# A change to a kernel

A Trainium2 kernel in Tile. Each change is traced through the code before it is run; then its result is given, and at the end why.

## The inputs

From the reference program:

~~~python
D_MODEL = 1024
BATCH = 1
SEQ = 512
DEPTH = 1
D_MIX = D_MODEL
D_ATTN = D_MIX // 2
D_LRU = D_MIX - D_ATTN
HEAD_DIM = 64
N_ATTN_HEADS = D_ATTN // HEAD_DIM
N_LRU_BLOCKS = 8
LRU_BLOCK = D_LRU // N_LRU_BLOCKS
CONV_WIDTH = 4
RG_C = 8.0
MOBA_BLOCK = 256
MOBA_TOPK = 3
Q_CHUNK = 32
D_IN = 4 * D_ATTN + 2 * D_LRU
EPS = 1e-6
kernel_name = "hybrid_moba_rglru_adaln"
_drawn_inputs = setup_inputs
def setup_inputs(seed: int = 0) -> dict:
    key = jax.random.key(seed)
    ks = jax.random.split(key, 20)
    f32 = jnp.float32
    L = DEPTH
    nrm = lambda k, shape, s: jax.random.normal(k, shape, f32) * s
    u = jax.random.uniform(ks[13], (L, D_LRU), f32, 0.9, 0.999)
    a0 = u ** (1.0 / RG_C)
    return {
        "x": jax.random.normal(ks[0], (BATCH, SEQ, D_MODEL), f32),
        "c": jax.random.normal(ks[1], (BATCH, D_MODEL), f32),
        "norm_w": 1.0 + nrm(ks[2], (L, D_MODEL), 0.05),
        "ada_w": nrm(ks[3], (L, D_MODEL, 3 * D_MODEL), D_MODEL ** -0.5),
        "ada_b": nrm(ks[4], (L, 3 * D_MODEL), 0.01),
        "w_in": nrm(ks[5], (L, D_MODEL, D_IN), D_MODEL ** -0.5),
        "conv_w": nrm(ks[6], (L, CONV_WIDTH, D_LRU), CONV_WIDTH ** -0.5),
        "conv_b": nrm(ks[7], (L, D_LRU), 0.01),
        "rg_a_w": nrm(ks[8], (L, N_LRU_BLOCKS, LRU_BLOCK, LRU_BLOCK), LRU_BLOCK ** -0.5),
        "rg_a_b": nrm(ks[9], (L, D_LRU), 0.01),
        "rg_x_w": nrm(ks[10], (L, N_LRU_BLOCKS, LRU_BLOCK, LRU_BLOCK), LRU_BLOCK ** -0.5),
        "rg_x_b": nrm(ks[11], (L, D_LRU), 0.01),
        "rg_lambda": jnp.log(a0) - jnp.log1p(-a0),
        "attn_out_norm_w": 1.0 + nrm(ks[14], (L, D_ATTN), 0.05),
        "lru_out_norm_w": 1.0 + nrm(ks[15], (L, D_LRU), 0.05),
        "w_out": nrm(ks[16], (L, D_MIX, D_MODEL), D_MIX ** -0.5),
        "final_norm_w": 1.0 + nrm(ks[17], (D_MODEL,), 0.05),
    }
def setup_inputs(seed=0):
    import zlib
    import numpy as np
    out = dict(_drawn_inputs(seed))
    spreads = {}
    factors = {'ada_b': 4.631,
     'conv_b': 8.0,
     'rg_a_b': 59.939,
     'rg_x_b': 23.333,
     'attn_out_norm_w': 3.379,
     'lru_out_norm_w': 3.894}
    for name, (base, spread) in spreads.items():
        noise = np.random.default_rng([zlib.crc32(name.encode()), seed]).standard_normal(out[name].shape)
        drawn = base * np.exp(spread * noise) if base else spread * noise
        out[name] = __import__('jax').numpy.asarray(drawn.astype(out[name].dtype))
    for name, factor in factors.items():
        out[name] = (out[name] * factor).astype(out[name].dtype)
    return out
~~~

## The kernel

This version passes the check below.

~~~python
from contextlib import ExitStack
import numpy as np
import concourse.bass as bass
import concourse.tile as tile
from concourse import mybir
from concourse._compat import with_exitstack
from concourse.masks import make_identity
F32 = mybir.dt.float32
F32R = mybir.dt.float32r
AF = mybir.ActivationFunctionType
OP = mybir.AluOpType
AX = mybir.AxisListType
P = 128
S = 512
D = 1024
KT = D // P
NT = S // P
HD = 64
EPS = 1e-6
NEG = -3e38
FIRST = [8, 9, 10, 11, 0, 4, 16]
REST = [17, 18, 19, 1, 5, 12, 20, 21, 13, 22, 23, 2, 6, 14, 3, 7, 15]
_V = [("c", 8), ("nw", 8), ("bsh", 8), ("bsc", 8), ("cw", 16), ("cb", 4), ("ba", 4), ("bx", 4),
      ("lam", 4), ("wa", 4), ("wl", 4)]
VOFF, NV = {}, 0
for _n, _w in _V:
    VOFF[_n] = (NV, NV + _w)
    NV += _w
@with_exitstack
def hybrid_kernel(ctx, tc, x, vecs, ada_ss, ada_g, bgate, w1, wt, gw, w_out, fnw, out):
    nc = tc.nc
    V, A, G, T = nc.vector, nc.scalar, nc.gpsimd, nc.tensor
    nosync = mybir.DependencyInfo(mybir.DependencyClass.NoSync, mybir.DependencyReason.DATA)
    cp = ctx.enter_context(tc.tile_pool(name="cp", bufs=1))
    sb = ctx.enter_context(tc.tile_pool(name="sb", bufs=2))
    pp = ctx.enter_context(tc.tile_pool(name="pp", bufs=2, space=bass.MemoryType.PSUM))
    ph = ctx.enter_context(ExitStack())
    late = {"pool": ph.enter_context(tc.tile_pool(name="first", bufs=2))}
    LATE = ("ada", "p0", "p1", "p2", "p3", "zs", "t0h", "t0l", "t1h", "t1l", "t2h", "t2l", "t3")
    BUFS = {"raw": 3, "wh": 3, "wl": 3, "ada": 7, "h": 8, "qk": 6, "zs": 2, "p0": 2, "p1": 2, "p2": 2, "p3": 2, "p8": 5, "junk": 1, "tmp": 4,
            "t0h": 2, "t0l": 2, "t1h": 2, "t1l": 2, "t2h": 2, "t2l": 2, "t3": 2}
    cnt = [0]
    def st(shape, tag, dt=F32):
        cnt[0] += 1
        return (late["pool"] if tag in LATE else sb).tile(shape, dt, tag=tag, bufs=BUFS[tag], name=f"{tag}_{cnt[0]}")
    def ps(tag, shape=(P, S)):
        cnt[0] += 1
        return pp.tile(list(shape), F32, tag=tag, bufs=2, name=f"ps_{tag}_{cnt[0]}")
    def const(shape, name, dt=F32):
        return cp.tile(shape, dt, tag=name, name=name)
    runs = {"set": None, "now": [], "before": []}
    def act(o, i, f, group=None, **kw):
        ins = A.activation(o, i, f, **kw)
        if group is not None:
            if runs["set"] != group:
                if runs["now"]:
                    runs["before"] = runs["now"]
                runs["set"], runs["now"] = group, []
            for b in runs["before"]:
                tc.add_manual_dep(ins.ins, b.ins.name, nosync, reason="activation table")
            runs["now"].append(ins)
        return ins
    def f32(ap):
        return ap.bitcast(F32)
    def sub_lo(eng, o, full, hi):
        eng.tensor_tensor(o, full, f32(hi), op=OP.subtract)
    vec = const([P, NV], "vec")
    nc.sync.dma_start(vec, vecs)
    def vc(name, i=None, n=1):
        a, b = VOFF[name]
        return vec[:, a:b] if i is None else vec[:, a + i:a + i + n]
    ident = const([P, P], "ident")
    make_identity(nc, ident)
    ones = const([P, P], "ones")
    G.memset(ones, 1.0)
    eps = const([P, 1], "eps")
    G.memset(eps, EPS)
    mhalf = const([P, NT], "mhalf")
    G.memset(mhalf, -0.5)
    DW = 512
    dist = const([P, DW], "dist")
    G.iota(dist, pattern=[[8, DW]], base=-8 * 384, channel_multiplier=-8, allow_small_or_imprecise_dtypes=True)
    G.affine_select(dist, dist, pattern=[[-1, DW]], base=384, channel_multiplier=1,
                    compare_op=OP.is_ge, fill=NEG)
    sc = const([P, KT], "sc")
    act(sc, vc("c"), AF.Sigmoid, "sigmoid")
    V.tensor_tensor(sc, sc, vc("c"), op=OP.mult)
    mb = const([P, KT, 2], "mb")
    V.tensor_copy(mb[:, :, 0], vc("bsh"))
    V.scalar_tensor_tensor(mb[:, :, 1], vc("bsc"), 1.0, vc("nw"), op0=OP.add, op1=OP.mult)
    whalf = const([P, 2, 4], "whalf")
    V.tensor_scalar(whalf[:, 0], vc("wa"), 0.5, None, op0=OP.mult)
    V.tensor_scalar(whalf[:, 1], vc("wl"), 0.5, None, op0=OP.mult)
    ada_t = {}
    def load_ada(j):
        ada_t[j] = []
        for h in range(2):
            t = st([P, 4, 2 * P], "ada")
            nc.sync.dma_start(t, ada_ss[j, h])
            ada_t[j].append(t)
    w1raw = {}
    def load_w1(k):
        w1raw[k] = st([P, 7 * P], "raw")
        nc.sync.dma_start(w1raw[k], w1[k])
    xs = []
    for t in range(NT):
        xt = st([P, D], "qk")
        nc.sync.dma_start(xt, x[t * P:(t + 1) * P])
        xs.append(xt)
    load_ada(0)
    load_w1(0)
    load_ada(1)
    load_w1(1)
    load_ada(2)
    load_w1(2)
    xT = [st([P, 4, S], "p8") for _ in range(2)]
    ss = const([P, NT], "ss")
    act(ss[:, 0:1], eps, AF.Sqrt, "sqrt")
    warm = ps("pt", (P, NT, P))
    for i in range(32):
        T.transpose(warm[:, i % NT], ident, ident)
    for t in range(NT):
        junk = st([P, D], "wl")
        act(junk, xs[t], AF.Square, accum_out=ss[:, t:t + 1])
        act(ss[:, t:t + 1], ss[:, t:t + 1], AF.Sqrt, "sqrt", scale=1.0 / D, bias=eps)
        V.reciprocal(ss[:, t:t + 1], ss[:, t:t + 1])
        V.tensor_scalar(xs[t], xs[t], ss[:, t:t + 1], None, op0=OP.mult)
        for h in range(2):
            b = ps(("acc", "pv", "s", "pt")[t], (P, 4, P))
            for i in range(4):
                T.transpose(b[:, i], xs[t][:, (4 * h + i) * P:(4 * h + i + 1) * P], ident)
            dst = xT[h][:, :, t * P:(t + 1) * P]
            if h == 0:
                act(dst, b, AF.Copy)
            else:
                V.tensor_copy(dst, b)
    hh, hl = {}, {}
    hiT = [st([P, 2, S], "h", F32R) for _ in range(4)]
    loT = [st([P, 2, S], "h", F32R) for _ in range(4)]
    AB = const([P, KT, 2], "AB")
    pv4 = [ps("acc"), ps("acc"), ps("pv"), ps("pv")]
    pq0, pk0, pxl0 = ps("s"), ps("s"), ps("pt")
    def modulate(j):
        acc = st([P, 2, 2 * P], "tmp")
        for k in range(KT):
            src = ada_t[j][k // 4][:, k % 4]
            o = acc[:, k % 2]
            if k < 2:
                V.tensor_scalar(o, src, sc[:, k:k + 1], None, op0=OP.mult)
            else:
                V.scalar_tensor_tensor(o, src, sc[:, k:k + 1], o, op0=OP.mult, op1=OP.add)
        pa = ps("pt", (P, 2, 2, P))
        for i in range(2):
            for k in range(2):
                T.transpose(pa[:, i, k], acc[:, k, i * P:(i + 1) * P], ident)
        mod = AB[:, j]
        junk = st([P, 2, P], "junk")
        act(junk, pa[:, 0], AF.Copy, accum_out=mod[:, 0:1])
        act(junk, pa[:, 1], AF.Identity, scale=vc("nw", j), accum_out=mod[:, 1:2])
        V.tensor_tensor(mod, mod, mb[:, j], op=OP.add)
        hf = st([P, S], "tmp")
        act(hf, xT[j // 4][:, j % 4], AF.Identity, scale=mod[:, 1:2], bias=mod[:, 0:1])
        hh[j], hl[j] = hiT[j // 2][:, j % 2], loT[j // 2][:, j % 2]
        act(hh[j], hf, AF.Copy)
        sub_lo(V, hl[j], hf, hh[j])
    def first(j):
        wh = st([P, 7 * P], "wh", F32R)
        wl = st([P, 7 * P], "wl", F32R)
        act(wh, w1raw[j], AF.Copy)
        sub_lo(G, wl, w1raw[j], wh)
        for a_, b_ in ((hh, wh), (hl, wh), (hh, wl)):
            s0 = j == 0 and b_ is wh and a_ is hh
            s1_ = j == KT - 1 and b_ is wl
            for n, pt_ in enumerate((pq0, pk0, pxl0)):
                T.matmul(pt_, b_[:, (4 + n) * P:(5 + n) * P], a_[j], start=s0, stop=s1_)
            for t in range(NT):
                T.matmul(pv4[t], a_[j][:, t * P:(t + 1) * P], b_[:, :4 * P], start=s0, stop=s1_)
    modulate(0)
    for j in range(KT):
        if 2 <= j < KT - 1:
            load_ada(j + 1)
            load_w1(j + 1)
        if j + 1 < KT:
            modulate(j + 1)
        first(j)
    lam = vc("lam")
    sp = const([P, 8, 4], "sp")
    ab, m, e, d2, s1, s2, pol, csp = (sp[:, i] for i in range(8))
    V.scalar_tensor_tensor(ab, lam, -1.0, lam, op0=OP.mult, op1=OP.max)
    tc.keep_in_program_order(act(e, ab, AF.Exp, "exp", scale=-1.0))
    V.tensor_scalar(m, lam, -1.0, 0.0, op0=OP.mult, op1=OP.max)
    V.tensor_scalar(d2, e, 2.0, None, op0=OP.add)
    V.reciprocal(d2, d2)
    V.tensor_tensor(s1, e, d2, op=OP.mult)
    V.tensor_tensor(s2, s1, s1, op=OP.mult)
    V.tensor_scalar(pol, s2, 2.0 / 15, 2.0 / 13, op0=OP.mult, op1=OP.add)
    for n in (11, 9, 7, 5, 3, 1):
        V.tensor_tensor(pol, pol, s2, op=OP.mult)
        V.tensor_scalar(pol, pol, 2.0 / n, None, op0=OP.add)
    V.tensor_tensor(pol, pol, s1, op=OP.mult)
    V.tensor_tensor(csp, m, pol, op=OP.add)
    V.tensor_scalar(csp, csp, 8.0, None, op0=OP.mult)
    nsp = const([P, 2, 4], "nsp")
    V.tensor_scalar(nsp[:, 0], csp, -1.0, None, op0=OP.mult)
    V.tensor_scalar(nsp[:, 1], csp, -2.0, None, op0=OP.mult)
    ph.close()
    late["pool"] = ctx.enter_context(tc.tile_pool(name="later", bufs=2))
    chunks = {}
    def load_chunk(i):
        r = st([P, KT, P], "raw")
        nc.sync.dma_start(r, wt[i])
        h_ = st([P, KT, P], "wh", F32R)
        l_ = st([P, KT, P], "wl", F32R)
        act(h_, r, AF.Copy)
        sub_lo(V if i % 2 else G, l_, r, h_)
        chunks[i] = (h_, l_)
    nxt = [0]
    def ahead(i):
        while nxt[0] < len(REST) and nxt[0] <= i:
            load_chunk(nxt[0])
            nxt[0] += 1
    def project(n, tag="acc"):
        i = REST.index(n)
        ahead(i + 2)
        h_, l_ = chunks.pop(i)
        o = ps(tag)
        for k in range(KT):
            T.matmul(o, h_[:, k], hh[k], start=k == 0, stop=False)
            T.matmul(o, h_[:, k], hl[k], start=False, stop=False)
            T.matmul(o, l_[:, k], hh[k], start=False, stop=k == KT - 1)
        return o
    vh = [const([P, S], f"vh{t}", F32R) for t in range(3)]
    vl = [const([P, S], f"vl{t}", F32R) for t in range(3)]
    v3 = const([P, S], "v3")
    lsum = const([P, 8, NT], "lsum")
    mneg = const([P, 8, NT], "mneg")
    def evac_v():
        for t in range(3):
            act(vh[t], pv4[t], AF.Copy)
            sub_lo(V, vl[t], pv4[t], vh[t])
        act(v3, pv4[3], AF.Copy)
    def evac_qk(p, pq, pk):
        q = st([P, 2, S], "qk", F32R)
        k1 = st([P, 2, S], "qk", F32R)
        k2 = st([P, 2, S], "qk", F32R)
        r = (slice(0, HD), slice(HD, P))
        for i in range(2):
            sl = 2.0 ** (2 * p + i + 1)
            act(q[r[i], i], pq[r[i]], AF.Copy, scale=sl)
            V.scalar_tensor_tensor(q[r[1 - i], i], pq[r[i]], sl, f32(q[r[i], i]), op0=OP.mult, op1=OP.subtract)
        for i in range(2):
            act(k1[r[i], i], pk[r[i]], AF.Copy)
            V.tensor_tensor(k1[r[1 - i], i], pk[r[i]], f32(k1[r[i], i]), op=OP.subtract)
        for i in range(2):
            act(k2[r[1 - i], i], pk[r[i]], AF.Copy)
            V.tensor_tensor(k2[r[i], i], pk[r[i]], f32(k1[r[i], i]), op=OP.subtract)
        return q, k1, k2
    def head_scores(hd, qk):
        p, i = divmod(hd, 2)
        q, k1, k2 = qk
        slope = 2.0 ** -(hd + 1)
        res = []
        for t in range(NT):
            w = (t + 1) * P
            wm = max(w, 2 * P)
            b = ps("s")
            T.matmul(b[:, :wm], q[:, i, t * P:(t + 1) * P], k1[:, i, :wm], start=True, stop=False)
            T.matmul(b[:, :wm], q[:, i, t * P:(t + 1) * P], k2[:, i, :wm], start=False, stop=True)
            pr = st([P, w], f"p{t}")
            V.tensor_tensor_reduce(pr[:, :w], b[:, :w], dist[:, 384 - t * P:384 - t * P + w], scale=-slope / 8,
                                   scalar=3.4e38, op0=OP.add, op1=OP.min, accum_out=mneg[:, hd, t:t + 1])
            act(pr[:, :w], pr[:, :w], AF.Exp, "exp", scale=-1.0, bias=mneg[:, hd, t:t + 1],
                accum_out=lsum[:, hd, t:t + 1])
            V.reciprocal(lsum[:, hd, t:t + 1], lsum[:, hd, t:t + 1])
            G.tensor_scalar(pr[:, :w], pr[:, :w], lsum[:, hd, t:t + 1], 1.0, op0=OP.mult, op1=OP.mult)
            res.append(pr)
        return res
    def head_out(hd, pr):
        p = hd // 2
        pt = []
        for kt in range(NT):
            w = S - kt * P
            b = ps("pt")
            for t in range(kt, NT):
                T.transpose(b[:, (t - kt) * P:(t - kt + 1) * P], pr[t][:, kt * P:(kt + 1) * P], ident)
            if kt < 3:
                h_ = st([P, w], f"t{kt}h", F32R)
                l_ = st([P, w], f"t{kt}l", F32R)
                act(h_, b[:, :w], AF.Copy)
                sub_lo(V, l_, b[:, :w], h_)
                pt.append((h_, l_))
            else:
                f_ = st([P, w], "t3")
                V.tensor_copy(f_, b[:, :w])
                pt.append(f_)
        o = ps("pv")
        vs = slice(p * P, (p + 1) * P)
        for kt in range(3):
            h_, l_ = pt[kt]
            T.matmul(o[:, kt * P:], vh[kt][:, vs], h_, start=kt == 0, stop=False)
            T.matmul(o[:, kt * P:], vh[kt][:, vs], l_, start=False, stop=False)
            T.matmul(o[:, kt * P:], vl[kt][:, vs], h_, start=False, stop=False)
        T.matmul(o[:, 3 * P:], v3[:, vs], pt[3], start=False, stop=True)
        return o
    def gate_z(o, pz):
        t = st([P, S], "tmp")
        act(t, pz, AF.Tanh, "exp", scale=0.5)
        V.scalar_tensor_tensor(o, t, 1.0, pz, op0=OP.add, op1=OP.mult)
    def lru_in(i, pxl, xc):
        act(xc[:, i], pxl, AF.Identity, scale=vc("cw", 12 + i), bias=vc("cb", i))
        for d in range(1, 4):
            V.scalar_tensor_tensor(xc[:, i, d:], pxl[:, :S - d], vc("cw", (3 - d) * 4 + i), xc[:, i, d:],
                                   op0=OP.mult, op1=OP.add)
    def lru_gates(i, xc, r, g):
        xh = st([P, S], "tmp", F32R)
        xl = st([P, S], "tmp", F32R)
        act(xh, xc[:, i], AF.Copy)
        sub_lo(V, xl, xc[:, i], xh)
        for n, (o, bias) in enumerate(((r, "ba"), (g, "bx"))):
            b = ps("acc")
            T.matmul(b, wbh[:, 4 * n + i], xh, start=True, stop=False)
            T.matmul(b, wbh[:, 4 * n + i], xl, start=False, stop=False)
            T.matmul(b, wbl[:, 4 * n + i], xh, start=False, stop=True)
            act(o[:, i], b, AF.Sigmoid, "sigmoid", bias=vc(bias, i))
    wbd = st([P, 8, P], "raw")
    G.memset(wbd, 0.0)
    for g in range(2):
        for h in range(2):
            nc.sync.dma_start(wbd[h * HD:(h + 1) * HD, 4 * g:4 * g + 4, h * HD:(h + 1) * HD], gw[g, h])
    wbh = st([P, 8, P], "wh", F32R)
    wbl = st([P, 8, P], "wl", F32R)
    ahead(1)
    evac_v()
    qk0 = evac_qk(0, pq0, pk0)
    xc = st([P, 4, S], "p8")
    r_ = st([P, 4, S], "p8")
    g_ = st([P, 4, S], "p8")
    lru_in(0, pxl0, xc)
    act(wbh, wbd, AF.Copy)
    sub_lo(G, wbl, wbd, wbh)
    lru_gates(0, xc, r_, g_)
    for i in range(1, 4):
        lru_in(i, project(16 + i), xc)
        lru_gates(i, xc, r_, g_)
    th = st([P, 4, S], "p8")
    a_ = st([P, 4, S], "p8")
    for i in range(4):
        act(th[:, i], r_[:, i], AF.Tanh, "sigmoid", scale=csp[:, i:i + 1])
    for i in range(4):
        act(a_[:, i], r_[:, i], AF.Exp, "exp", scale=nsp[:, 0, i:i + 1])
        act(r_[:, i], r_[:, i], AF.Exp, "exp", scale=nsp[:, 1, i:i + 1])
        V.scalar_tensor_tensor(th[:, i], r_[:, i], 1.0, th[:, i], op0=OP.add, op1=OP.mult)
        G.tensor_tensor(g_[:, i], g_[:, i], xc[:, i], op=OP.mult)
    for i in range(4):
        act(th[:, i], th[:, i], AF.Sqrt, "sqrt")
        G.tensor_tensor(g_[:, i], g_[:, i], th[:, i], op=OP.mult)
        V.tensor_tensor_scan(g_[:, i], a_[:, i], g_[:, i], initial=0.0, op0=OP.mult, op1=OP.add)
    yl = g_
    pr0 = [head_scores(i, qk0) for i in range(2)]
    gi = const([P, D], "gi")
    G.memset(gi, 0.0)
    nc.sync.dma_start(gi[0:1], bgate)
    for k in range(KT):
        t = st([P, D], "raw")
        nc.sync.dma_start(t, ada_g[k * P:(k + 1) * P])
        V.scalar_tensor_tensor(gi, t, sc[:, k:k + 1], gi, op0=OP.mult, op1=OP.add)
    def attend(hd, pr, zs, yzf, sq):
        p, i = divmod(hd, 2)
        r = slice(i * HD, (i + 1) * HD)
        o = head_out(hd, pr)
        V.scalar_tensor_tensor(yzf[r], zs[r], whalf[r, 0, p:p + 1], o[r], op0=OP.mult, op1=OP.mult)
        act(sq[r], o[r], AF.Square)
    stat = const([P, 2, S], "stat")
    yz = {}
    def pair(p, qk, pr, filler):
        zs = st([P, S], "zs")
        gate_z(zs, project(12 + p))
        if pr is None:
            pr = [head_scores(2 * p + i, qk) for i in range(2)]
        filler()
        yzf = st([P, S], "tmp")
        sq = stat[:, 0] if p == 0 else st([P, S], "tmp")
        for i in range(2):
            attend(2 * p + i, pr[i], zs, yzf, sq)
        act(yz["ah"][:, p], yzf, AF.Copy)
        sub_lo(V, yz["al"][:, p], yzf, yz["ah"][:, p])
        if p:
            G.tensor_tensor(stat[:, 0], stat[:, 0], sq, op=OP.add)
    def lru_out(i):
        zs = st([P, S], "tmp")
        gate_z(zs, project(20 + i))
        sq = stat[:, 1] if i == 0 else st([P, S], "tmp")
        act(sq, yl[:, i], AF.Square)
        if i:
            G.tensor_tensor(stat[:, 1], stat[:, 1], sq, op=OP.add)
        V.scalar_tensor_tensor(zs, zs, whalf[:, 1, i:i + 1], yl[:, i], op0=OP.mult, op1=OP.mult)
        act(yz["lh"][:, i], zs, AF.Copy)
        sub_lo(V, yz["ll"][:, i], zs, yz["lh"][:, i])
    rs = const([P, 2, NT], "rs")
    def row_stat(i):
        b = ps("pt", (P, NT, P))
        for t in range(NT):
            T.transpose(b[:, t], stat[:, i, t * P:(t + 1) * P], ident)
        V.tensor_reduce(rs[:, i], b, axis=AX.X, op=OP.add)
        V.tensor_scalar(rs[:, i], rs[:, i], 1.0 / S, EPS, op0=OP.mult, op1=OP.add)
        G.tensor_tensor(rs[:, i], rs[:, i], mhalf, op=OP.pow)
    yz["lh"] = st([P, 4, S], "p8", F32R)
    yz["ll"] = st([P, 4, S], "p8", F32R)
    qk = {}
    def next_qk(p):
        pq = project(p)
        pk = project(4 + p)
        qk[p] = evac_qk(p, pq, pk)
    next_qk(1)
    yz["ah"] = st([P, 4, S], "p8", F32R)
    yz["al"] = st([P, 4, S], "p8", F32R)
    pair(0, qk0, pr0, lambda: None)
    lru_out(0)
    lru_out(1)
    def f1():
        lru_out(2)
        lru_out(3)
        next_qk(2)
    pair(1, qk[1], None, f1)
    pair(2, qk[2], None, lambda: next_qk(3))
    gb = const([P, D], "gb")
    def gate_bcast():
        for n in range(2):
            b = ps("acc")
            T.matmul(b, ones, gi[:, n * S:(n + 1) * S], start=True, stop=True)
            V.tensor_copy(gb[:, n * S:(n + 1) * S], b)
    gate_bcast()
    woh, wol = {}, {}
    where = {4: ("ada", "ada"), 5: ("wh", "wl"), 6: ("wh", "wl"), 7: ("wh", "wl"),
             0: ("h", "h"), 1: ("h", "h"), 2: ("h", "h"), 3: ("h", "h")}
    def load_wo(c):
        r = st([P, D], "raw")
        nc.sync.dma_start(r, w_out[c * P:(c + 1) * P])
        G.tensor_tensor(r, r, gb, op=OP.mult)
        if c == 4:
            w2 = st([P, 2, D], "p8", F32R)
            woh[c], wol[c] = w2[:, 0], w2[:, 1]
        else:
            woh[c] = st([P, D], where[c][0], F32R)
            wol[c] = st([P, D], where[c][1], F32R)
        act(woh[c], r, AF.Copy)
        sub_lo(V, wol[c], r, woh[c])
    xo = []
    def fl():
        for c in (4, 5, 6, 7):
            load_wo(c)
    pair(3, qk[3], None, lambda: None)
    fl()
    row_stat(1)
    for c in range(4):
        load_wo(c)
    fw = st([P, D], "raw")
    nc.sync.dma_start(fw, fnw.to_broadcast([P, D]))
    for t in range(NT):
        xt = st([P, D], "qk")
        nc.sync.dma_start(xt, x[t * P:(t + 1) * P])
        xo.append(xt)
    row_stat(0)
    def outproj(b, yh, yl_, c0, t, n):
        ts_, ns = slice(t * P, (t + 1) * P), slice(n * S, (n + 1) * S)
        for i in range(4):
            c = c0 + i
            T.matmul(b, yh[:, i, ts_], woh[c][:, ns], start=i == 0, stop=False)
            T.matmul(b, yl_[:, i, ts_], woh[c][:, ns], start=False, stop=False)
            T.matmul(b, yh[:, i, ts_], wol[c][:, ns], start=False, stop=i == 3)
    fs = const([P, NT, 2], "fs")
    for t in range(NT):
        for n in range(2):
            ns = slice(n * S, (n + 1) * S)
            b = ps("acc")
            outproj(b, yz["lh"], yz["ll"], 4, t, n)
            V.scalar_tensor_tensor(xo[t][:, ns], b, rs[:, 1, t:t + 1], xo[t][:, ns], op0=OP.mult, op1=OP.add)
    for t in range(NT):
        for n in range(2):
            ns = slice(n * S, (n + 1) * S)
            b = ps("s" if n else "pv")
            outproj(b, yz["ah"], yz["al"], 0, t, n)
            V.scalar_tensor_tensor(xo[t][:, ns], b, rs[:, 0, t:t + 1], xo[t][:, ns], op0=OP.mult, op1=OP.add)
            junk = st([P, S], "tmp")
            act(junk, xo[t][:, ns], AF.Square, accum_out=fs[:, t, n:n + 1])
        f = fs[:, t, 0:1]
        V.tensor_tensor(f, f, fs[:, t, 1:2], op=OP.add)
        act(f, f, AF.Sqrt, "sqrt", scale=1.0 / D, bias=eps)
        V.reciprocal(f, f)
        for n in range(2):
            ns = slice(n * S, (n + 1) * S)
            V.scalar_tensor_tensor(xo[t][:, ns], xo[t][:, ns], f, fw[:, ns], op0=OP.mult, op1=OP.mult)
            nc.sync.dma_start(out[t * P:(t + 1) * P, ns], xo[t][:, ns])
TC = {"schedule_with_timeline_sim": True}
def _layout(i):
    g = {k: np.asarray(v) for k, v in i.items()}
    def cols(a):
        return a.reshape(-1, P).T
    ada = g["ada_w"][0]
    w = g["w_in"][0].reshape(KT, P, 24, P)
    parts = {
        "c": cols(g["c"][0]), "nw": cols(g["norm_w"][0]), "bsh": cols(g["ada_b"][0, :D]),
        "bsc": cols(g["ada_b"][0, D:2 * D]), "cw": cols(g["conv_w"][0]), "cb": cols(g["conv_b"][0]),
        "ba": cols(g["rg_a_b"][0]), "bx": cols(g["rg_x_b"][0]), "lam": cols(g["rg_lambda"][0]),
        "wa": cols(g["attn_out_norm_w"][0]), "wl": cols(g["lru_out_norm_w"][0]),
    }
    gates = np.stack([g["rg_a_w"][0], g["rg_x_w"][0]]).reshape(2, 4, 2, HD, HD)
    a = {
        "x": g["x"][0],
        "vecs": np.concatenate([parts[n] for n, _ in _V], axis=1),
        "ada_ss": ada[:, :2 * D].reshape(2, 4, P, 2, KT, P).transpose(4, 0, 2, 1, 3, 5).reshape(KT, 2, P, 4, 2 * P),
        "ada_g": ada[:, 2 * D:],
        "bgate": g["ada_b"][:, 2 * D:],
        "w1": w[:, :, FIRST].reshape(KT, P, len(FIRST) * P),
        "wt": w[:, :, REST].transpose(2, 1, 0, 3),
        "gw": gates.transpose(0, 2, 3, 1, 4),
        "w_out": g["w_out"][0],
        "fnw": g["final_norm_w"].reshape(1, D),
    }
    return {k: np.ascontiguousarray(v) for k, v in a.items()}
def kernel(**inputs):
    import concourse.bacc as _bacc
    from concourse.bass_utils import run_bass_kernel_spmd as _run
    nc = _bacc.Bacc("TRN2", target_bir_lowering=False, num_devices=1)
    arrays, args = {}, []
    for name, a in _layout(inputs).items():
        arrays[f"in_{name}"] = a
        args.append(nc.dram_tensor(f"in_{name}", a.shape, mybir.dt.from_np(a.dtype), kind="ExternalInput").ap())
    o = nc.dram_tensor("out_y", (S, D), F32, kind="ExternalOutput").ap()
    with tile.TileContext(nc, **TC) as tc:
        hybrid_kernel(tc, *args, o)
    r = _run(nc, [arrays], core_ids=[0])
    return r.results[0]["out_y"].reshape(1, S, D)
~~~

## The check

Each version is built for the chip and then run in the instruction-level simulator with its race detector on. The run must end, and the outputs must be finite and agree with the reference within bounds. A version can fail by a data race, a semaphore race, a deadlock, NaN or inf, wrong values, a read of memory that it has not written, or a refusal by the build. The simulator fills memory that was never written with NaN and refuses most reads of bytes that still belong to an earlier tile. Tile gives a tile its slot at its first write; tiles of one tag take their slots in the order in which the code first writes them, while other ready work may be reordered; a deadlock over slots is found when the kernel is built.

## Change 1, to the kernel above

~~~diff
--- before.py
+++ after.py
@@ -16,10 +16,14 @@
 KT = D // P
 NT = S // P
 HD = 64
+MANUAL = {mybir.EngineType.PE}
 EPS = 1e-6
 NEG = -3e38
 FIRST = [8, 9, 10, 11, 0, 4, 16]
-REST = [17, 18, 19, 1, 5, 12, 20, 21, 13, 22, 23, 2, 6, 14, 3, 7, 15]
+REST = [1, 5, 12, 17, 18, 13, 19, 2, 6, 20, 21, 14, 3, 7, 22, 23, 15]
+FS, FT = 1, 1
+FA = [7, 5, 5, 6, 6, 6, 4, 4]
+FC = [6, 6, 6, 6, 6, 6, 4, 0]
 _V = [("c", 8), ("nw", 8), ("bsh", 8), ("bsc", 8), ("cw", 16), ("cb", 4), ("ba", 4), ("bx", 4),
       ("lam", 4), ("wa", 4), ("wl", 4)]
 VOFF, NV = {}, 0
@@ -36,8 +40,8 @@
     pp = ctx.enter_context(tc.tile_pool(name="pp", bufs=2, space=bass.MemoryType.PSUM))
     ph = ctx.enter_context(ExitStack())
     late = {"pool": ph.enter_context(tc.tile_pool(name="first", bufs=2))}
-    LATE = ("ada", "p0", "p1", "p2", "p3", "zs", "t0h", "t0l", "t1h", "t1l", "t2h", "t2l", "t3")
-    BUFS = {"raw": 3, "wh": 3, "wl": 3, "ada": 7, "h": 8, "qk": 6, "zs": 2, "p0": 2, "p1": 2, "p2": 2, "p3": 2, "p8": 5, "junk": 1, "tmp": 4,
+    LATE = ("ada", "junk", "ag", "part", "p0", "p1", "p2", "p3", "zs", "t0h", "t0l", "t1h", "t1l", "t2h", "t2l", "t3")
+    BUFS = {"raw": 3, "wh": 3, "wl": 3, "ada": 7, "h": 8, "qk": 6, "zs": 2, "p0": 2, "p1": 2, "p2": 2, "p3": 2, "p8": 5, "ag": 2, "junk": 1, "tmp": 4, "part": 2,
             "t0h": 2, "t0l": 2, "t1h": 2, "t1l": 2, "t2h": 2, "t2l": 2, "t3": 2}
     cnt = [0]
     def st(shape, tag, dt=F32):
@@ -64,6 +68,7 @@
         return ap.bitcast(F32)
     def sub_lo(eng, o, full, hi):
         eng.tensor_tensor(o, full, f32(hi), op=OP.subtract)
+    ctx.enter_context(tc.manual_schedule(engines=MANUAL))
     vec = const([P, NV], "vec")
     nc.sync.dma_start(vec, vecs)
     def vc(name, i=None, n=1):
@@ -140,7 +145,7 @@
     AB = const([P, KT, 2], "AB")
     pv4 = [ps("acc"), ps("acc"), ps("pv"), ps("pv")]
     pq0, pk0, pxl0 = ps("s"), ps("s"), ps("pt")
-    def modulate(j):
+    def chain(j):
         acc = st([P, 2, 2 * P], "tmp")
         for k in range(KT):
             src = ada_t[j][k // 4][:, k % 4]
@@ -149,6 +154,8 @@
                 V.tensor_scalar(o, src, sc[:, k:k + 1], None, op0=OP.mult)
             else:
                 V.scalar_tensor_tensor(o, src, sc[:, k:k + 1], o, op0=OP.mult, op1=OP.add)
+        return acc
+    def modulate(j, acc):
         pa = ps("pt", (P, 2, 2, P))
         for i in range(2):
             for k in range(2):
@@ -175,14 +182,21 @@
                 T.matmul(pt_, b_[:, (4 + n) * P:(5 + n) * P], a_[j], start=s0, stop=s1_)
             for t in range(NT):
                 T.matmul(pv4[t], a_[j][:, t * P:(t + 1) * P], b_[:, :4 * P], start=s0, stop=s1_)
-    modulate(0)
+            yield
+    acc = chain(0)
+    modulate(0, acc)
     for j in range(KT):
         if 2 <= j < KT - 1:
             load_ada(j + 1)
             load_w1(j + 1)
         if j + 1 < KT:
-            modulate(j + 1)
-        first(j)
+            acc = chain(j + 1)
+        steps = first(j)
+        next(steps)
+        next(steps)
+        if j + 1 < KT:
+            modulate(j + 1, acc)
+        next(steps)
     lam = vc("lam")
     sp = const([P, 8, 4], "sp")
     ab, m, e, d2, s1, s2, pol, csp = (sp[:, i] for i in range(8))
@@ -219,16 +233,32 @@
         while nxt[0] < len(REST) and nxt[0] <= i:
             load_chunk(nxt[0])
             nxt[0] += 1
-    def project(n, tag="acc"):
-        i = REST.index(n)
-        ahead(i + 2)
-        h_, l_ = chunks.pop(i)
-        o = ps(tag)
-        for k in range(KT):
-            T.matmul(o, h_[:, k], hh[k], start=k == 0, stop=False)
-            T.matmul(o, h_[:, k], hl[k], start=False, stop=False)
-            T.matmul(o, l_[:, k], hh[k], start=False, stop=k == KT - 1)
-        return o
+    queue = []
+    def fill(n):
+        while n > 0 and queue:
+            name, gen = queue[0]
+            try:
+                next(gen)
+                n -= 1
+            except StopIteration:
+                queue.pop(0)
+    def need(name):
+        while any(q[0] == name for q in queue):
+            fill(1)
+    def project(n, done, tag="acc"):
+        def gen():
+            i = REST.index(n)
+            ahead(i + 2)
+            h_, l_ = chunks.pop(i)
+            o = ps(tag)
+            for k in range(KT):
+                T.matmul(o, h_[:, k], hh[k], start=k == 0, stop=False)
+                T.matmul(o, h_[:, k], hl[k], start=False, stop=False)
+                T.matmul(o, l_[:, k], hh[k], start=False, stop=k == KT - 1)
+                if k == KT - 1:
+                    done(o)
+                yield
+        queue.append((n, gen()))
     vh = [const([P, S], f"vh{t}", F32R) for t in range(3)]
     vl = [const([P, S], f"vl{t}", F32R) for t in range(3)]
     v3 = const([P, S], "v3")
@@ -239,27 +269,31 @@
             act(vh[t], pv4[t], AF.Copy)
             sub_lo(V, vl[t], pv4[t], vh[t])
         act(v3, pv4[3], AF.Copy)
-    def evac_qk(p, pq, pk):
+    qk = {}
+    half = (slice(0, HD), slice(HD, P))
+    def evac_q(p, pq):
         q = st([P, 2, S], "qk", F32R)
+        for i, r in enumerate(half):
+            sl = 2.0 ** (2 * p + i + 1)
+            act(q[r, i], pq[r], AF.Copy, scale=sl)
+            V.scalar_tensor_tensor(q[half[1 - i], i], pq[r], sl, f32(q[r, i]), op0=OP.mult, op1=OP.subtract)
+        qk[p] = [q]
+    def evac_k(p, pk):
         k1 = st([P, 2, S], "qk", F32R)
         k2 = st([P, 2, S], "qk", F32R)
-        r = (slice(0, HD), slice(HD, P))
-        for i in range(2):
-            sl = 2.0 ** (2 * p + i + 1)
-            act(q[r[i], i], pq[r[i]], AF.Copy, scale=sl)
-            V.scalar_tensor_tensor(q[r[1 - i], i], pq[r[i]], sl, f32(q[r[i], i]), op0=OP.mult, op1=OP.subtract)
-        for i in range(2):
-            act(k1[r[i], i], pk[r[i]], AF.Copy)
-            V.tensor_tensor(k1[r[1 - i], i], pk[r[i]], f32(k1[r[i], i]), op=OP.subtract)
-        for i in range(2):
-            act(k2[r[1 - i], i], pk[r[i]], AF.Copy)
-            V.tensor_tensor(k2[r[i], i], pk[r[i]], f32(k1[r[i], i]), op=OP.subtract)
-        return q, k1, k2
-    def head_scores(hd, qk):
+        for i, r in enumerate(half):
+            act(k1[r, i], pk[r], AF.Copy)
+            V.tensor_tensor(k1[half[1 - i], i], pk[r], f32(k1[r, i]), op=OP.subtract)
+        for i, r in enumerate(half):
+            act(k2[half[1 - i], i], pk[r], AF.Copy)
+            V.tensor_tensor(k2[r, i], pk[r], f32(k1[r, i]), op=OP.subtract)
+        qk[p] += [k1, k2]
+    prob = {}
+    def scores(hd):
         p, i = divmod(hd, 2)
-        q, k1, k2 = qk
+        q, k1, k2 = qk[p]
         slope = 2.0 ** -(hd + 1)
-        res = []
+        prob[hd] = []
         for t in range(NT):
             w = (t + 1) * P
             wm = max(w, 2 * P)
@@ -267,135 +301,141 @@
             T.matmul(b[:, :wm], q[:, i, t * P:(t + 1) * P], k1[:, i, :wm], start=True, stop=False)
             T.matmul(b[:, :wm], q[:, i, t * P:(t + 1) * P], k2[:, i, :wm], start=False, stop=True)
             pr = st([P, w], f"p{t}")
-            V.tensor_tensor_reduce(pr[:, :w], b[:, :w], dist[:, 384 - t * P:384 - t * P + w], scale=-slope / 8,
-                                   scalar=3.4e38, op0=OP.add, op1=OP.min, accum_out=mneg[:, hd, t:t + 1])
-            act(pr[:, :w], pr[:, :w], AF.Exp, "exp", scale=-1.0, bias=mneg[:, hd, t:t + 1],
-                accum_out=lsum[:, hd, t:t + 1])
-            V.reciprocal(lsum[:, hd, t:t + 1], lsum[:, hd, t:t + 1])
-            G.tensor_scalar(pr[:, :w], pr[:, :w], lsum[:, hd, t:t + 1], 1.0, op0=OP.mult, op1=OP.mult)
-            res.append(pr)
-        return res
-    def head_out(hd, pr):
+            mn, ls = mneg[:, hd, t:t + 1], lsum[:, hd, t:t + 1]
+            V.tensor_tensor_reduce(pr, b[:, :w], dist[:, 384 - t * P:384 - t * P + w], scale=-slope / 8,
+                                   scalar=3.4e38, op0=OP.add, op1=OP.min, accum_out=mn)
+            act(pr, pr, AF.Exp, "exp", scale=-1.0, bias=mn, accum_out=ls)
+            V.reciprocal(ls, ls)
+            G.tensor_scalar(pr, pr, ls, 1.0, op0=OP.mult, op1=OP.mult)
+            prob[hd].append(pr)
+            fill(FS)
+    def attend(hd):
         p = hd // 2
+        pr = prob.pop(hd)
         pt = []
+        b = None
         for kt in range(NT):
             w = S - kt * P
-            b = ps("pt")
+            if kt < 3:
+                b = ps("pt")
+                c0 = 0
+            else:
+                c0 = 2 * P
             for t in range(kt, NT):
-                T.transpose(b[:, (t - kt) * P:(t - kt + 1) * P], pr[t][:, kt * P:(kt + 1) * P], ident)
+                T.transpose(b[:, c0 + (t - kt) * P:c0 + (t - kt + 1) * P], pr[t][:, kt * P:(kt + 1) * P], ident)
+            bb = b[:, c0:c0 + w]
             if kt < 3:
                 h_ = st([P, w], f"t{kt}h", F32R)
                 l_ = st([P, w], f"t{kt}l", F32R)
-                act(h_, b[:, :w], AF.Copy)
-                sub_lo(V, l_, b[:, :w], h_)
+                act(h_, bb, AF.Copy)
+                sub_lo(V, l_, bb, h_)
                 pt.append((h_, l_))
             else:
                 f_ = st([P, w], "t3")
-                V.tensor_copy(f_, b[:, :w])
+                V.tensor_copy(f_, bb)
                 pt.append(f_)
+            if kt != 2:
+                fill(FT)
         o = ps("pv")
         vs = slice(p * P, (p + 1) * P)
         for kt in range(3):
             h_, l_ = pt[kt]
             T.matmul(o[:, kt * P:], vh[kt][:, vs], h_, start=kt == 0, stop=False)
+            T.matmul(o[:, kt * P:], vl[kt][:, vs], h_, start=False, stop=False)
             T.matmul(o[:, kt * P:], vh[kt][:, vs], l_, start=False, stop=False)
-            T.matmul(o[:, kt * P:], vl[kt][:, vs], h_, start=False, stop=False)
         T.matmul(o[:, 3 * P:], v3[:, vs], pt[3], start=False, stop=True)
         return o
     def gate_z(o, pz):
         t = st([P, S], "tmp")
         act(t, pz, AF.Tanh, "exp", scale=0.5)
         V.scalar_tensor_tensor(o, t, 1.0, pz, op0=OP.add, op1=OP.mult)
-    def lru_in(i, pxl, xc):
+    def lru_in(i, pxl):
         act(xc[:, i], pxl, AF.Identity, scale=vc("cw", 12 + i), bias=vc("cb", i))
         for d in range(1, 4):
             V.scalar_tensor_tensor(xc[:, i, d:], pxl[:, :S - d], vc("cw", (3 - d) * 4 + i), xc[:, i, d:],
                                    op0=OP.mult, op1=OP.add)
-    def lru_gates(i, xc, r, g):
-        xh = st([P, S], "tmp", F32R)
-        xl = st([P, S], "tmp", F32R)
-        act(xh, xc[:, i], AF.Copy)
-        sub_lo(V, xl, xc[:, i], xh)
-        for n, (o, bias) in enumerate(((r, "ba"), (g, "bx"))):
-            b = ps("acc")
-            T.matmul(b, wbh[:, 4 * n + i], xh, start=True, stop=False)
-            T.matmul(b, wbh[:, 4 * n + i], xl, start=False, stop=False)
-            T.matmul(b, wbl[:, 4 * n + i], xh, start=False, stop=True)
-            act(o[:, i], b, AF.Sigmoid, "sigmoid", bias=vc(bias, i))
-    wbd = st([P, 8, P], "raw")
-    G.memset(wbd, 0.0)
-    for g in range(2):
-        for h in range(2):
-            nc.sync.dma_start(wbd[h * HD:(h + 1) * HD, 4 * g:4 * g + 4, h * HD:(h + 1) * HD], gw[g, h])
-    wbh = st([P, 8, P], "wh", F32R)
-    wbl = st([P, 8, P], "wl", F32R)
-    ahead(1)
-    evac_v()
-    qk0 = evac_qk(0, pq0, pk0)
-    xc = st([P, 4, S], "p8")
-    r_ = st([P, 4, S], "p8")
-    g_ = st([P, 4, S], "p8")
-    lru_in(0, pxl0, xc)
-    act(wbh, wbd, AF.Copy)
-    sub_lo(G, wbl, wbd, wbh)
-    lru_gates(0, xc, r_, g_)
-    for i in range(1, 4):
-        lru_in(i, project(16 + i), xc)
-        lru_gates(i, xc, r_, g_)
-    th = st([P, 4, S], "p8")
-    a_ = st([P, 4, S], "p8")
-    for i in range(4):
-        act(th[:, i], r_[:, i], AF.Tanh, "sigmoid", scale=csp[:, i:i + 1])
-    for i in range(4):
-        act(a_[:, i], r_[:, i], AF.Exp, "exp", scale=nsp[:, 0, i:i + 1])
-        act(r_[:, i], r_[:, i], AF.Exp, "exp", scale=nsp[:, 1, i:i + 1])
-        V.scalar_tensor_tensor(th[:, i], r_[:, i], 1.0, th[:, i], op0=OP.add, op1=OP.mult)
-        G.tensor_tensor(g_[:, i], g_[:, i], xc[:, i], op=OP.mult)
-    for i in range(4):
-        act(th[:, i], th[:, i], AF.Sqrt, "sqrt")
-        G.tensor_tensor(g_[:, i], g_[:, i], th[:, i], op=OP.mult)
-        V.tensor_tensor_scan(g_[:, i], a_[:, i], g_[:, i], initial=0.0, op0=OP.mult, op1=OP.add)
-    yl = g_
-    pr0 = [head_scores(i, qk0) for i in range(2)]
-    gi = const([P, D], "gi")
-    G.memset(gi, 0.0)
-    nc.sync.dma_start(gi[0:1], bgate)
-    for k in range(KT):
-        t = st([P, D], "raw")
-        nc.sync.dma_start(t, ada_g[k * P:(k + 1) * P])
-        V.scalar_tensor_tensor(gi, t, sc[:, k:k + 1], gi, op0=OP.mult, op1=OP.add)
-    def attend(hd, pr, zs, yzf, sq):
+    def lru_gates():
+        wbd = st([P, 8, P], "raw")
+        G.memset(wbd, 0.0)
+        for g in range(2):
+            for h in range(2):
+                nc.sync.dma_start(wbd[half[h], 4 * g:4 * g + 4, half[h]], gw[g, h])
+        wbh = st([P, 8, P], "wh", F32R)
+        wbl = st([P, 8, P], "wl", F32R)
+        act(wbh, wbd, AF.Copy)
+        sub_lo(G, wbl, wbd, wbh)
+        for i in range(4):
+            xh = st([P, S], "tmp", F32R)
+            xl = st([P, S], "tmp", F32R)
+            act(xh, xc[:, i], AF.Copy)
+            sub_lo(V, xl, xc[:, i], xh)
+            for n, (o, bias) in enumerate(((lr, "ba"), (lg, "bx"))):
+                b = ps("pv")
+                T.matmul(b, wbh[:, 4 * n + i], xh, start=True, stop=False)
+                T.matmul(b, wbl[:, 4 * n + i], xh, start=False, stop=False)
+                T.matmul(b, wbh[:, 4 * n + i], xl, start=False, stop=True)
+                act(o[:, i], b, AF.Sigmoid, "sigmoid", bias=vc(bias, i))
+        for i in range(4):
+            G.tensor_tensor(lg[:, i], lg[:, i], xc[:, i], op=OP.mult)
+        la = st([P, 4, S], "p8")
+        for i in range(4):
+            th = st([P, S], "tmp")
+            act(th, lr[:, i], AF.Tanh, "exp", scale=csp[:, i:i + 1])
+            act(la[:, i], lr[:, i], AF.Exp, "exp", scale=nsp[:, 0, i:i + 1])
+            act(lr[:, i], lr[:, i], AF.Exp, "exp", scale=nsp[:, 1, i:i + 1])
+            V.scalar_tensor_tensor(lr[:, i], lr[:, i], 1.0, th, op0=OP.add, op1=OP.mult)
+        return la
+    def lru_scan(la):
+        for i in range(4):
+            act(lr[:, i], lr[:, i], AF.Sqrt, "sqrt")
+            G.tensor_tensor(lg[:, i], lg[:, i], lr[:, i], op=OP.mult)
+            V.tensor_tensor_scan(lg[:, i], la[:, i], lg[:, i], initial=0.0, op0=OP.mult, op1=OP.add)
+    def gate_chain():
+        G.memset(gb, 0.0)
+        nc.sync.dma_start(gb[0:1], bgate)
+        for k in range(KT):
+            for n in range(2):
+                ns = slice(n * S, (n + 1) * S)
+                t = st([P, S], "ag")
+                nc.sync.dma_start(t, ada_g[k * P:(k + 1) * P, ns])
+                V.scalar_tensor_tensor(gb[:, ns], t, sc[:, k:k + 1], gb[:, ns], op0=OP.mult, op1=OP.add)
+    def gate_bcast():
+        for n in range(2):
+            b = ps("pv")
+            T.matmul(b, ones, gb[:, n * S:(n + 1) * S], start=True, stop=True)
+            V.tensor_copy(gb[:, n * S:(n + 1) * S], b)
+    stat = const([P, 2, S], "stat")
+    zs = {}
+    yz = {}
+    part = {}
+    def z_attn(p, pz):
+        zs[p] = st([P, S], "zs")
+        gate_z(zs[p], pz)
+    def head(hd):
         p, i = divmod(hd, 2)
-        r = slice(i * HD, (i + 1) * HD)
-        o = head_out(hd, pr)
-        V.scalar_tensor_tensor(yzf[r], zs[r], whalf[r, 0, p:p + 1], o[r], op0=OP.mult, op1=OP.mult)
+        need(12 + p)
+        o = attend(hd)
+        if i == 0:
+            part[p] = (st([P, S], "part"), stat[:, 0] if p == 0 else st([P, S], "part"))
+        yzf, sq = part[p]
+        r = half[i]
+        V.scalar_tensor_tensor(yzf[r], zs[p][r], whalf[r, 0, p:p + 1], o[r], op0=OP.mult, op1=OP.mult)
         act(sq[r], o[r], AF.Square)
-    stat = const([P, 2, S], "stat")
-    yz = {}
-    def pair(p, qk, pr, filler):
-        zs = st([P, S], "zs")
-        gate_z(zs, project(12 + p))
-        if pr is None:
-            pr = [head_scores(2 * p + i, qk) for i in range(2)]
-        filler()
-        yzf = st([P, S], "tmp")
-        sq = stat[:, 0] if p == 0 else st([P, S], "tmp")
-        for i in range(2):
-            attend(2 * p + i, pr[i], zs, yzf, sq)
-        act(yz["ah"][:, p], yzf, AF.Copy)
-        sub_lo(V, yz["al"][:, p], yzf, yz["ah"][:, p])
-        if p:
-            G.tensor_tensor(stat[:, 0], stat[:, 0], sq, op=OP.add)
-    def lru_out(i):
-        zs = st([P, S], "tmp")
-        gate_z(zs, project(20 + i))
+        if i == 1:
+            act(yz["ah"][:, p], yzf, AF.Copy)
+            sub_lo(V, yz["al"][:, p], yzf, yz["ah"][:, p])
+            if p:
+                G.tensor_tensor(stat[:, 0], stat[:, 0], sq, op=OP.add)
+    def lru_out(i, pz):
+        z = st([P, S], "tmp")
+        gate_z(z, pz)
         sq = stat[:, 1] if i == 0 else st([P, S], "tmp")
-        act(sq, yl[:, i], AF.Square)
+        act(sq, lg[:, i], AF.Square)
         if i:
             G.tensor_tensor(stat[:, 1], stat[:, 1], sq, op=OP.add)
-        V.scalar_tensor_tensor(zs, zs, whalf[:, 1, i:i + 1], yl[:, i], op0=OP.mult, op1=OP.mult)
-        act(yz["lh"][:, i], zs, AF.Copy)
-        sub_lo(V, yz["ll"][:, i], zs, yz["lh"][:, i])
+        V.scalar_tensor_tensor(z, z, whalf[:, 1, i:i + 1], lg[:, i], op0=OP.mult, op1=OP.mult)
+        act(yz["lh"][:, i], z, AF.Copy)
+        sub_lo(V, yz["ll"][:, i], z, yz["lh"][:, i])
     rs = const([P, 2, NT], "rs")
     def row_stat(i):
         b = ps("pt", (P, NT, P))
@@ -404,35 +444,7 @@
         V.tensor_reduce(rs[:, i], b, axis=AX.X, op=OP.add)
         V.tensor_scalar(rs[:, i], rs[:, i], 1.0 / S, EPS, op0=OP.mult, op1=OP.add)
         G.tensor_tensor(rs[:, i], rs[:, i], mhalf, op=OP.pow)
-    yz["lh"] = st([P, 4, S], "p8", F32R)
-    yz["ll"] = st([P, 4, S], "p8", F32R)
-    qk = {}
-    def next_qk(p):
-        pq = project(p)
-        pk = project(4 + p)
-        qk[p] = evac_qk(p, pq, pk)
-    next_qk(1)
-    yz["ah"] = st([P, 4, S], "p8", F32R)
-    yz["al"] = st([P, 4, S], "p8", F32R)
-    pair(0, qk0, pr0, lambda: None)
-    lru_out(0)
-    lru_out(1)
-    def f1():
-        lru_out(2)
-        lru_out(3)
-        next_qk(2)
-    pair(1, qk[1], None, f1)
-    pair(2, qk[2], None, lambda: next_qk(3))
-    gb = const([P, D], "gb")
-    def gate_bcast():
-        for n in range(2):
-            b = ps("acc")
-            T.matmul(b, ones, gi[:, n * S:(n + 1) * S], start=True, stop=True)
-            V.tensor_copy(gb[:, n * S:(n + 1) * S], b)
-    gate_bcast()
     woh, wol = {}, {}
-    where = {4: ("ada", "ada"), 5: ("wh", "wl"), 6: ("wh", "wl"), 7: ("wh", "wl"),
-             0: ("h", "h"), 1: ("h", "h"), 2: ("h", "h"), 3: ("h", "h")}
     def load_wo(c):
         r = st([P, D], "raw")
         nc.sync.dma_start(r, w_out[c * P:(c + 1) * P])
@@ -441,45 +453,108 @@
             w2 = st([P, 2, D], "p8", F32R)
             woh[c], wol[c] = w2[:, 0], w2[:, 1]
         else:
-            woh[c] = st([P, D], where[c][0], F32R)
-            wol[c] = st([P, D], where[c][1], F32R)
+            woh[c] = st([P, D], "wh" if c > 4 else "h", F32R)
+            wol[c] = st([P, D], "wl" if c > 4 else "h", F32R)
         act(woh[c], r, AF.Copy)
         sub_lo(V, wol[c], r, woh[c])
     xo = []
-    def fl():
-        for c in (4, 5, 6, 7):
-            load_wo(c)
-    pair(3, qk[3], None, lambda: None)
-    fl()
-    row_stat(1)
-    for c in range(4):
-        load_wo(c)
-    fw = st([P, D], "raw")
-    nc.sync.dma_start(fw, fnw.to_broadcast([P, D]))
-    for t in range(NT):
-        xt = st([P, D], "qk")
-        nc.sync.dma_start(xt, x[t * P:(t + 1) * P])
-        xo.append(xt)
-    row_stat(0)
-    def outproj(b, yh, yl_, c0, t, n):
+    def out_steps(b, yh, yl_, c0, t, n):
         ts_, ns = slice(t * P, (t + 1) * P), slice(n * S, (n + 1) * S)
         for i in range(4):
             c = c0 + i
             T.matmul(b, yh[:, i, ts_], woh[c][:, ns], start=i == 0, stop=False)
             T.matmul(b, yl_[:, i, ts_], woh[c][:, ns], start=False, stop=False)
             T.matmul(b, yh[:, i, ts_], wol[c][:, ns], start=False, stop=i == 3)
+            yield
+    def out_lru(t, n):
+        def gen():
+            ns = slice(n * S, (n + 1) * S)
+            b = ps("acc")
+            for i, _ in enumerate(out_steps(b, yz["lh"], yz["ll"], 4, t, n)):
+                if i == 3:
+                    V.scalar_tensor_tensor(xo[t][:, ns], b, rs[:, 1, t:t + 1], xo[t][:, ns], op0=OP.mult, op1=OP.add)
+                yield
+        queue.append((("o", t, n), gen()))
+    gb = const([P, D], "gb")
+    xc = st([P, 4, S], "p8")
+    evac_q(0, pq0)
+    evac_k(0, pk0)
+    ahead(1)
+    project(1, lambda o: evac_q(1, o), "pt")
+    project(5, lambda o: evac_k(1, o))
+    project(12, lambda o: z_attn(0, o))
+    for i in (1, 2):
+        project(16 + i, lambda o, i=i: lru_in(i, o))
+    project(13, lambda o: z_attn(1, o))
+    project(19, lambda o: lru_in(3, o))
+    project(2, lambda o: evac_q(2, o))
+    project(6, lambda o: evac_k(2, o))
+    for i in (0, 1):
+        project(20 + i, lambda o, i=i: lru_out(i, o))
+    project(14, lambda o: z_attn(2, o))
+    project(3, lambda o: evac_q(3, o))
+    project(7, lambda o: evac_k(3, o))
+    for i in (2, 3):
+        project(20 + i, lambda o, i=i: lru_out(i, o))
+    project(15, lambda o: z_attn(3, o))
+    evac_v()
+    lru_in(0, pxl0)
+    fill(6)
+    scores(0)
+    la = None
+    for hd in range(8):
+        if hd < 7:
+            q = (hd + 1) // 2
+            if q:
+                need(q)
+                need(4 + q)
+            scores(hd + 1)
+        if hd == 0:
+            gate_chain()
+        if hd == 1:
+            yz["ah"] = st([P, 4, S], "p8", F32R)
+            yz["al"] = st([P, 4, S], "p8", F32R)
+        if hd == 2:
+            need(19)
+            gate_bcast()
+            lr = st([P, 4, S], "p8")
+            lg = st([P, 4, S], "p8")
+            la = lru_gates()
+        if hd == 3:
+            lru_scan(la)
+            yz["lh"] = st([P, 4, S], "p8", F32R)
+            yz["ll"] = st([P, 4, S], "p8", F32R)
+        if hd == 5:
+            need(15)
+            for c in (4, 5, 6, 7):
+                load_wo(c)
+            for t in range(NT):
+                xt = st([P, D], "qk")
+                nc.sync.dma_start(xt, x[t * P:(t + 1) * P])
+                xo.append(xt)
+            row_stat(1)
+            for c in range(4):
+                load_wo(c)
+            for t in range(NT):
+                for n in range(2):
+                    out_lru(t, n)
+        fill(FA[hd])
+        head(hd)
+        fill(FC[hd])
+    fw = st([P, D], "raw")
+    nc.sync.dma_start(fw, fnw.to_broadcast([P, D]))
+    fill(1000)
     fs = const([P, NT, 2], "fs")
+    first_out = True
     for t in range(NT):
         for n in range(2):
             ns = slice(n * S, (n + 1) * S)
-            b = ps("acc")
-            outproj(b, yz["lh"], yz["ll"], 4, t, n)
-            V.scalar_tensor_tensor(xo[t][:, ns], b, rs[:, 1, t:t + 1], xo[t][:, ns], op0=OP.mult, op1=OP.add)
-    for t in range(NT):
-        for n in range(2):
-            ns = slice(n * S, (n + 1) * S)
-            b = ps("s" if n else "pv")
-            outproj(b, yz["ah"], yz["al"], 0, t, n)
+            b = ps(("s", "pv")[n])
+            for _ in out_steps(b, yz["ah"], yz["al"], 0, t, n):
+                pass
+            if first_out:
+                row_stat(0)
+                first_out = False
             V.scalar_tensor_tensor(xo[t][:, ns], b, rs[:, 0, t:t + 1], xo[t][:, ns], op0=OP.mult, op1=OP.add)
             junk = st([P, S], "tmp")
             act(junk, xo[t][:, ns], AF.Square, accum_out=fs[:, t, n:n + 1])
~~~

### Trace

1. Hunks, in order.
 - Constants: `MANUAL = {PE}`, a new `REST` order, fill counts `FS, FT, FA, FC`.
 - Pools: `junk` moves to the phase pool; tags `ag` and `part` (2 bufs each) are added.
 - `tc.manual_schedule(engines=MANUAL)` now covers the kernel.
 - `modulate` is split into `chain` and `modulate`; `first` becomes a generator of three steps.
 - `project` becomes a queued generator of eight steps with a `done` callback; `fill` and `need` drain the queue.
 - `evac_qk` is split; `scores` and `attend` call `fill`; kt=3 transposes share the kt=2 `pt` bank at column 256.
 - LRU gates move to hd==2, with `wbd`/`wbh`/`wbl` from tags `raw`/`wh`/`wl`, and PSUM tag `pv`.
 - `gi` is dropped and `gb` serves for both; `out_lru` is queued; `row_stat(0)` moves into the final loop.

2. Space. Const bytes per partition, padded to 32: vec 288, ident 512, ones 512, eps 32, mhalf 32, dist 2048, sc 32, mb 64, whalf 32, ss 32, AB 64, sp 128, nsp 32, six vh/vl 12288, v3 2048, lsum and mneg 256, gb 4096, stat 4096, rs and fs 64. That is 26656. Pool `sb`: raw, wh, wl 36864; h 32768; qk 24576; p8 40960; tmp 8192; sum 143360. Pool `later`: p0 to p3 10240, zs 4096, t0 8192, t1 6144, t2 4096, t3 1024, ag 4096, part 4096; sum 41984. The total is 212000 bytes. The Trainium skill's SBUF page gives about 208 KiB usable, 212992 bytes. It fits by about 800.

3. First phase. At j, two steps of `first(j)` run on PE, then the `pa` transposes of `modulate(j + 1, acc)`, then the third. Can `pt` starve? `pxl0` holds one `pt` slot and `pa` rotates in the other, read by ACT only. `wh` and `wl` of j are freed by step three; the modulation does not need them. `xT` is read before `xc` is needed. This closes.

4. Shared `pt` bank in `attend`: kt=2 fills columns 0 to 255, kt=3 writes 256 to 383. Does the second transpose disturb the first? The Trainium skill's PSUM page says a `first_mm` clears bits, not data, and nothing here accumulates afterwards. Closed.

5. Queue order is 1, 5, 12, 17, 18, 13, 19, 2, 6, 20, 21, 14, 3, 7, 22, 23, 15, equal to `REST`. Item m therefore owns steps 8m+1 to 8m+8. `done(o)` runs at the eighth step, but the generator yields after it, so the entry stays in `queue` until another `next(gen)` raises StopIteration.
 In `fill(1)`, `except StopIteration: queue.pop(0)` leaves `n` at 1. The loop then takes a step of the following project. So whenever `need` has to pop an entry, it also runs one step of the next item, if there is one.

6. Step counts by hand. `fill(6)`: 6. `scores(0)`, four `fill(FS)`: 10.
 - hd=0: q=0, no need; `scores(1)`: 14; FA 7: 21; `need(12)` runs 22, 23, 24, then pops and runs 25; `attend` fills at kt 0, 1, 3: 28; FC 6: 34.
 - hd=1: items 1 and 5 are gone; `scores(2)`: 38; FA 5: 43; `attend`: 46; FC 6: 52.
 - hd=2: `scores(3)`: 56.
 Item 19 has index 6, steps 49 to 56, so it has just finished but is still listed. `need(19)` pops it and executes step 57, the first step of project 2, index 7.

7. What does step 57 do to the weight slots? It runs `ahead(i + 2)` with i=7. Chunks 0 to 8 were loaded before, since index 6 called `ahead(8)`; so chunk 9 is loaded now. Its `wh` tile takes the slot of chunk 6, free because project 19 is complete. With `"wh": 3` the slots now hold chunks 7, 8 and 9; `wl` likewise. Only k=0 of project 2 has been traced; k=1 to 7 also read chunk 7's `h_` and `l_`.

8. Next in code come `gate_bcast()` and `la = lru_gates()`. There `wbh = st([P, 8, P], "wh", F32R)` is first written by `act(wbh, wbd, AF.Copy)`. Can a slot be had? Chunk 7 is released only after its last reader, step 64. Chunk 8 is read in steps 65 to 72, chunk 9 later. None is free until PE executes steps 58 to 64.
 The `wh` write of chunk 9 precedes that of `wbh` in the code, and same-tag first writes keep that order, so `wbh` cannot take chunk 6's slot instead.

9. Could PE run steps 58 to 64 first? They are traced by `fill(FA[hd])` and the fills in `attend`, after `lru_gates` returns, and `lru_gates` has no fill in it. Its `T.matmul(b, wbh[:, 4 * n + i], xh, start=True, stop=False)` is earlier in the PE stream. PE is named in `manual_schedule`, which, read by its name and by the interleaving built around it, keeps PE in program order; its own code is not printed. Then this matmul waits for `wbh`, `wbh` waits for chunk 7's release, and that release waits for matmuls behind this one on PE. The cycle closes, and no reordering of ACT or GpSimd breaks it. `wl` has the same cycle.

10. Remaining places. `qk` holds six tiles for pairs 0 and 1; pair 2's q is written at step 64, after `scores(1)`, and closes. `p8`: `xc`, `ah`, `al`, `lr`, `lg` are five; `la` follows the last read of `xc`. `lru_out(0)` would come at step 80: hd=2 ends at 71, `need(6)` takes it to 73, `scores(4)` to 77, then `lru_scan(la)` and `yz["lh"]` are set. No missing key. `load_wo` for c 0 to 3 needs the `h` slots after `need(15)` has drained every projection. `gate_chain` zeroes `gb` before its row DMA, and `gate_bcast` reads each half before overwriting it. These close.

11. Weighing: the space fits narrowly; queue names and producers are sound. The one fault is the overshoot of `need(19)`, which leaves project 2 one-eighth issued when the gate weights ask for its slot. With PE in program order the wait cycle is present on every schedule. The forecast is a deadlock over slots, found when the kernel is built.

Verdict before the run: it deadlocks (chance of passing: 7 in 100).

### Result

The version deadlocked.

~~~text
DeadlockException: Deadlock detected!
Tile tmp_244_1302 (needed by I-1304, InstActivation from kernel.py::57) is waiting for a slot of tag 'tmp' of pool 'sb' (bufs=4); all of that tag's slots are held by tmp_236_1274, tmp_237_1275, tmp_240_1288, tmp_241_1289.
Tile wh_234_1270 (needed by I-1272, InstActivation from kernel.py::57) is waiting for a slot of tag 'wh' of pool 'sb' (bufs=3); all of that tag's slots are held by wh_197_1104, wh_214_1181, wh_226_1248.
Tile raw_293_1549 (needed by I-1550, InstDMACopy from kernel.py::225) is waiting for a slot of tag 'raw' of pool 'sb' (bufs=3); all of that tag's slots are held by raw_233_1264, raw_268_1408, raw_277_1464.
If the tiles on a line above must be live at the same time, raise bufs= for their tag or give some of them another tag.
  line 605, in kernel: with tile.TileContext(nc, **TC) as tc:
~~~

## Trying a fix

Steps 5 to 9 of the trace found this. The names count out to it: `wh_197`, `wh_214` and `wh_226` are chunks 7, 8 and 9, and `wh_234` is `wbh`. `tmp_244`, the third `xh`, and `raw_293` wait behind it. `need` has to stop at its own item's end.

~~~diff
--- before.py
+++ after.py
@@ -245,5 +245,8 @@
     def need(name):
         while any(q[0] == name for q in queue):
-            fill(1)
+            try:
+                next(queue[0][1])
+            except StopIteration:
+                queue.pop(0)
     def project(n, done, tag="acc"):
         def gen():
~~~

`need(19)` now ends at step 56, so only chunks 7 and 8 hold `wh` and `wl`, and the gate weights take the slots of chunk 6. Space is unchanged. Later counts shift: `scores(4)` ends at step 76, still before `lru_out(0)` at 80. At hd=5 the fourth `xo` waits for `scores(7)`, 19 output steps on, but is used only at step 28. An unseen race or scheduler rule remains the main risk. Chance of passing: 85 in 100.

The patched version passed the check.

The pass confirms that ending the drain at its own item removes the cycle of waits; it was not run on a chip. The patch cures the fault for the check. It gives up only the extra step that each popping `need` ran into the next project, so the counts that follow are one lower until `need(15)` drains the queue. The queue, the fill counts and the manual order on PE stay. Making `fill` lower `n` on a pop also looks possible, but was not tried.

## Why change 1 failed

The rule is Tile's: a tile needs a slot at its first write, and tiles of one tag are first written in code order. With PE kept in program order, the slot of a tile that PE reads must therefore not depend on matmuls that the code issues on PE after that tile's own readers.

Before the change, only the two chunks of `ahead(1)` held `wh` and `wl` ahead of the gate weights, and `project` issued all its matmuls in one call, so none stood half issued.

On a chip. The build stops while the instructions are being ordered, so no program exists and nothing reaches a chip.

The trace in hindsight. Steps 6 to 9 decided it: the count to step 57, chunk 9 loaded early, then the wait of `wbh` on chunk 7. Recounted, 212000 bytes, steps 56, 57, 71 and 80, and the three chunks all hold for the failing version. Step 9 rested on `manual_schedule`, whose code is not printed; the deadlock is consistent with PE kept in program order. The trace did not foresee the `tmp` and `raw` lines, which are consequences. The `wl` cycle of step 9 is not named in the message; `sub_lo(G, wbl, wbd, wbh)` also waits for `wbh`, and the `wl` tiles of chunks 7, 8 and 9 have readers behind the gate matmuls as well. The pass of the patched version supports the narrow space sum and the closures of step 10, with counts that shift slightly there.

To carry over. When generators interleave matmuls under a manually ordered PE, count the steps, including the one a drain loop takes after a pop, and check which items, partly issued or not yet begun, hold the slots of a tag before a new tile of that tag is first written for an earlier matmul.
